# A change to a kernel

A Trainium2 kernel in Tile for eight cores. Each change is traced through the code before it is run; then its result is given, and at the end why.

## The inputs

From the reference program:

~~~python
D_MODEL = 1024
BATCH = 1
SEQ = 1024
DEPTH = 2
GRID_W = 64
CTX_LEN = 256
ROPE_BASE = 10000.0
A_HEADS = 4
A_DQK = D_MODEL // (8 * A_HEADS)
A_DV = 2 * A_DQK
A_WIDTH = A_HEADS * A_DV
A_QK = A_HEADS * 2 * A_DQK
Q_BLOCK = 128
B_HEADS = 4
B_DK = D_MODEL // (4 * B_HEADS)
B_DV = D_MODEL // (4 * B_HEADS)
B_WIDTH = B_HEADS * B_DV
B_QK = B_HEADS * B_DK
RET_CHUNK = 128
RET_LOG_GAMMA = tuple(math.log(1.0 - 2.0 ** (-5 - h)) for h in range(B_HEADS))
C_GROUPS = 4
C_WIDTH = D_MODEL // 4
C_GW = C_WIDTH // C_GROUPS
POOL_WINDOWS = (2, 4, 8, 16)
D_WIDTH = D_MODEL // 4
CONV_K = 31
MIX_WIDTH = A_WIDTH + B_WIDTH + C_WIDTH + D_WIDTH
D_FF = ((8 * D_MODEL + 3 * 256 - 1) // (3 * 256)) * 256
COL_SIZES = (A_QK, A_WIDTH, B_QK, B_WIDTH, A_QK, B_QK, B_WIDTH, B_WIDTH, C_WIDTH, 2 * D_WIDTH)
CTX_COLS = A_QK + A_WIDTH + B_QK + B_WIDTH
IN_COLS = sum(COL_SIZES)
kernel_name = 'hybrid_diffusion_parallel_groups'
_drawn_inputs = setup_float32
def setup_float32(seed: int = 0) -> dict:
    key = jax.random.key(0)
    ks = jax.random.split(key, 28)
    L, D = DEPTH, D_MODEL
    def nrm(k, shape, s):
        return jax.random.normal(k, shape, jnp.float32) * s
    def gain(k, shape):
        return 1.0 + 0.1 * jax.random.normal(k, shape, jnp.float32)
    return {
        'x': nrm(ks[0], (BATCH, SEQ, D), 1.0),
        'c': nrm(ks[1], (BATCH, D), 1.0),
        'ctx': nrm(ks[2], (BATCH, CTX_LEN, D), 1.0),
        'c_ctx': nrm(ks[3], (D,), 1.0),
        'w_ada': nrm(ks[4], (L, D, 6 * D), 0.5 * D ** -0.5),
        'b_ada': nrm(ks[5], (L, 6 * D), 0.02),
        'g_pre_mix': gain(ks[6], (L, D)),
        'g_post_mix': gain(ks[7], (L, D)),
        'g_pre_ffn': gain(ks[8], (L, D)),
        'g_post_ffn': gain(ks[9], (L, D)),
        'w_in': nrm(ks[10], (L, D, IN_COLS), D ** -0.5),
        'w_out': nrm(ks[11], (L, MIX_WIDTH, D), MIX_WIDTH ** -0.5),
        'lam_q1': nrm(ks[12], (L, A_DQK), 0.1),
        'lam_k1': nrm(ks[13], (L, A_DQK), 0.1),
        'lam_q2': nrm(ks[14], (L, A_DQK), 0.1),
        'lam_k2': nrm(ks[15], (L, A_DQK), 0.1),
        'g_subln': gain(ks[16], (L, A_DV)),
        'w_pool': nrm(ks[17], (L, C_GROUPS, C_GW, C_GW), C_GW ** -0.5),
        's_pool': 0.5 + 0.1 * jax.random.normal(ks[18], (L, C_WIDTH), jnp.float32),
        'conv_w': nrm(ks[19], (L, CONV_K, 1, D_WIDTH), CONV_K ** -0.5),
        'conv_b': nrm(ks[20], (L, D_WIDTH), 0.02),
        'conv_ln_g': gain(ks[21], (L, D_WIDTH)),
        'conv_ln_b': nrm(ks[22], (L, D_WIDTH), 0.02),
        'w_conv_out': nrm(ks[23], (L, D_WIDTH, D_WIDTH), D_WIDTH ** -0.5),
        'w_ffn_gate': nrm(ks[24], (L, D, D_FF), D ** -0.5),
        'w_ffn_up': nrm(ks[25], (L, D, D_FF), D ** -0.5),
        'w_ffn_down': nrm(ks[26], (L, D_FF, D), D_FF ** -0.5),
    }
def setup_float32(seed=0):
    import zlib
    import numpy as np
    out = dict(_drawn_inputs(seed))
    spreads = {}
    factors = {'lam_q1': 26.857,
     'lam_k1': 5.361,
     'lam_q2': 8.0,
     'lam_k2': 200.0,
     'conv_b': 8.0,
     'conv_ln_g': 2.724,
     'conv_ln_b': 35.899,
     'g_subln': 3.816,
     's_pool': 3.522}
    for name, (base, spread) in spreads.items():
        noise = np.random.default_rng([zlib.crc32(name.encode()), seed]).standard_normal(out[name].shape)
        drawn = base * np.exp(spread * noise) if base else spread * noise
        out[name] = jnp.asarray(drawn.astype(out[name].dtype))
    for name, factor in factors.items():
        out[name] = (out[name] * factor).astype(out[name].dtype)
    return out
def setup_inputs():
    return {k: jnp.asarray(v).astype(jnp.bfloat16) for k, v in setup_float32(0).items()}
~~~

## The kernel

This version passes the check below. Parts that the changes do not touch are left out, as marked.

~~~python
import math
import numpy as np
import concourse.bass as bass
import concourse.tile as tile
from concourse import mybir
F32 = mybir.dt.float32
BF16 = mybir.dt.bfloat16
ALU = mybir.AluOpType
ACTF = mybir.ActivationFunctionType
AX = mybir.AxisListType
RG = [list(range(8))]
P = 128
KT = 8
TL = 128
TC = 32
DFF = 2816
FT = 22
def input_shard_spec():
    return {"x": (None, ("core_a", "core_b", "hbm"), None)}
# ... lines 20 to 29 stand in the diff
    b = np.zeros((8, P, B_N), np.float32)
    def rope(d, t):
        nf = d // 4
        inv = np.float32(10000.0) ** (-np.arange(nf, dtype=np.float32) / np.float32(nf))
        row = (t // 64).astype(np.float32)
        col = (t % 64).astype(np.float32)
        ang = np.concatenate([row[:, None] * inv, col[:, None] * inv], -1)
        return np.cos(ang), np.sin(ang)
    def band(w, n, tin, tout):
        lo = np.clip(tout - w // 2, 0, n)
        hi = np.clip(tout + w - w // 2, 0, n)
        m = ((tin[:, None] >= lo[None]) & (tin[:, None] < hi[None]) & (tin[:, None] >= 0) & (tin[:, None] < n))
        m = m / (hi - lo)[None].astype(np.float64)
        return m - (tin[:, None] == tout[None])
# ... lines 44 to 54 stand in the diff
        cc = np.arange(128)[None]
        j = np.arange(128)
# ... lines 57 to 67 left out
        f[r, :, F_EPS] = 4e-6 / (dq * dq)
        f[r, :, F_HM + r % 2] = 1.0
# ... lines 70 to 94 stand in the diff
    V, S, G, T = nc.vector, nc.scalar, nc.gpsimd, nc.tensor
    out = outs[0]
    ftab, btab = _tables()
    ftab_d = nc.inline_tensor(ftab, name="ftab")
    btab_d = nc.inline_tensor(btab, name="btab")
    ident_d = nc.inline_tensor(_bf16(np.eye(P)), name="identb")
    identf_d = nc.inline_tensor(np.eye(P, dtype=np.float32), name="identf")
    pid = nc.sync.partition_id()
    pidv = nc.vector.partition_id()
    pidg = nc.gpsimd.partition_id()
    from contextlib import ExitStack
    with ExitStack() as es:
        es.enter_context(nc.allow_low_precision(reason="bf16 operands"))
        es.enter_context(nc.allow_non_contiguous_dma(reason="small tables"))
        per = es.enter_context(tc.tile_pool(name="per", bufs=1))
        wk = es.enter_context(tc.tile_pool(name="wk", bufs=1))
        wp = es.enter_context(tc.tile_pool(name="wp", bufs=8))
        ps = es.enter_context(tc.psum_pool(name="ps", bufs=2))
        def psm(shape, dt=F32):
            return ps.tile(shape, dt, name="m", tag="m", bufs=2)
        def pss(shape, dt=F32):
            return ps.tile(shape, dt, name="s", tag="s", bufs=3)
        ENG = {mybir.EngineType.PE, mybir.EngineType.DVE, mybir.EngineType.Activation, mybir.EngineType.SP}
        def after(inst, dep):
            tc.add_manual_dep(inst.ins, dep.ins.name, mybir.DependencyInfo(mybir.DependencyClass.Sync, mybir.DependencyReason.DATA), reason="stream gate")
# ... lines 120 to 131 left out
            return wp.tile([P, 4096], BF16, name=name, tag="w")
        wada = [ins["w_ada"][l].rearrange("(p k) c -> p k c", k=KT) for l in range(2)]
# ... lines 134 to 141 stand in the diff
        for b in range(2):
            nc.sync.dma_start(out=c_sb[16 * b:16 * b + 16, :], in_=ins["ctx"][0, bass.ds(pid * 16 + 128 * b, 16), :])
        ident = per.tile([P, P], BF16, name="ident")
        nc.scalar.dma_start(out=ident[:], in_=ident_d[:, :])
        identf = per.tile([P, P], F32, name="identf")
        VOFF = {}
# ... lines 148 to 161 left out
        V.memset(ones[:], 1.0 / 1024)
        ones4 = per.tile([P, 1], BF16, name="ones4")
# ... lines 164 to 169 stand in the diff
        S.activation(out=cth[:], in_=csv, func=ACTF.Tanh, scale=0.5)
        V.tensor_scalar(out=cth[:], in0=cth[:], scalar1=0.5, scalar2=0.5, op0=ALU.mult, op1=ALU.add)
        V.tensor_tensor(out=cs[:], in0=cth[:], in1=csv, op=ALU.mult)
        nc.scalar.dma_start(out=identf[:], in_=identf_d[:, :])
        for nm_, o, n in vlist:
# ... lines 175 to 189 stand in the diff
            wi = ins["w_in"][l].rearrange("(k p) c -> p k c", p=P)
            for j in range(j0, j1):
                n = 512 if j < 5 else 256
                t_ = wtile(f"win{l}_{j}")
# ... lines 194 to 229 left out
        ft = per.tile([P, F_N], F32, name="ft")
# ... lines 231 to 238 stand in the diff
            nc.sync.dma_start(out=lamr[:, i, :, :].rearrange("p l d -> p (l d)"),
                              in_=ins[nm_][:, :].rearrange("l d -> (l d)").unsqueeze(0).partition_broadcast(P))
# ... lines 241 to 249 left out
        wa1 = []
        o = 256
        for l, c0, n in ((0, 2048, 512), (1, 0, 256), (1, 2048, 512)):
# ... lines 253 to 275 stand in the diff
        nlam = per.tile([P, 2], F32, name="nlam")
        gsub = per.tile([P, 2, 64], F32, name="gsub")
        def small_vecs():
            pv = psm([P, 4, 32], BF16)
# ... lines 280 to 303 left out
        def build_diag(l, pieces=((0, 16), (16, 31))):
            dg = [wk.tile([P, 31, P], BF16, name="diag", tag="diag", bufs=2) for _ in range(2)]
            def piece(c_, j0, j1):
                V.tensor_tensor(out=dg[c_][:, j0:j1, :], in0=ident[:].unsqueeze(1).to_broadcast([P, j1 - j0, P]),
                                in1=cw[:, l, c_, j0:j1].unsqueeze(2).to_broadcast([P, j1 - j0, P]), op=ALU.mult)
# ... lines 309 to 315 stand in the diff
                T.transpose(px[:, k, :], x_sb[:, 128 * kk:128 * kk + 128], ident[:])
                T.transpose(pc[:, k, :], c_sb[:, 128 * kk:128 * kk + 128], ident[0:TC, 0:TC])
# ... lines 318 to 330 stand in the diff
            cvec = mv[:, l, 8 + 24 * which:16 + 24 * which, :]
            V.tensor_scalar(out=amod[:, l, which], in0=cvec, scalar1=1.0, scalar2=None, op0=ALU.add)
            g_ = vcol(("g_pre_mix", "g_pre_ffn")[which], l, 0, 8).unsqueeze(2).to_broadcast([P, KT, 2])
            V.tensor_tensor(out=amod[:, l, which], in0=amod[:, l, which], in1=g_, op=ALU.mult)
        def mk_g(l, which):
# ... lines 336 to 341 stand in the diff
            pr = alloc()
# ... lines 343 to 404 left out
        NQA, NQB, NKA, NKB, NVB, NVA = 0, 64, 128, 192, 256, 320
        recv = per.tile([P, 10, 392], BF16, name="recv")
        G.memset(recv[:], 0.0)
# ... lines 408 to 437 stand in the diff
        startup.__exit__(None, None, None)
        for l in range(2):
            last = l == 1
            nq = TL if last else 160
            w_in = w_in0 if l == 0 else w_in1
            with tc.manual_schedule(engines=ENG):
# ... lines 444 to 451 left out
                def ctx_chunks(js):
                    pm = psm([P, 512])
                    for k in range(KT):
                        for i, j in enumerate(js):
                            n = 512 if j < 5 else 256
                            T.matmul(pm[32 * i:32 * i + 32, 0:n], u[:, k, TL:160], w_in[j][:, k, :],
                                     start=(k == 0), stop=(k == KT - 1), tile_position=(0, 32 * i))
                    return [pm[32 * i:32 * i + 32, :] for i in range(len(js))]
                def hf64(ap):
                    return ap.rearrange("p (h f) -> p h f", f=64)
# ... lines 462 to 466 left out
                p01 = pss([P, 2, 512])
# ... lines 468 to 487 stand in the diff
                    G.memset(scv[:, :, 0, 0:NKA], 0.0)
# ... lines 489 to 494 stand in the diff
                gth = wk.tile([P, 512], F32, name="gth", tag="x")
# ... lines 496 to 498 left out
                with tc.collective(replica_groups=RG, shared_outs=[recv[:]], sems=1) as cc:
                    (rs,) = cc.sems
                    i1 = cc.remote_dma_broadcast_einops(recv[:, 2:10, 0:384], send[:], remote_sem=rs, rearrange="R p S f -> S p R f")
                    i2 = cc.remote_dma_broadcast_einops(recv[:, 0:2, 0:384], sendc[:], remote_sem=rs,
# ... lines 503 to 509 stand in the diff
                th = wk.tile([P, 256], F32, name="th", tag="c")
# ... lines 511 to 532 stand in the diff
                S.activation(out=gth[:], in_=p3[:], func=ACTF.Tanh, scale=0.5)
                g_ins = V.scalar_tensor_tensor(out=gate[:], in0=gth[:], scalar=1.0, in1=p3[:], op0=ALU.add, op1=ALU.mult)
# ... lines 535 to 547 stand in the diff
                if l == 0:
                    w_in1 = load_in(1)
                kws = wk.tile([P, 2, 1280], BF16, name="kws", tag="C")
                kw = kws[:, 0].rearrange("p (c b d) -> p c b d", c=2, b=10)
                scd = kws[:, 1].rearrange("p (b t) -> p b t", b=10)
# ... lines 553 to 601 left out
                def zinit(t_, n):
                    T.matmul(t_, zer[0:1, 0:P], zer[0:1, 0:n], start=True, stop=False, skip_group_check=True)
                class Attn:
                    def __init__(self, b0, nb, nkb):
                        self.b0, self.nb, self.nkb = b0, nb, nkb
                    def start(self, alloc=None):
                        self.po = (alloc or psm)([P, 2, self.nb, 65])
                        zinit(self.po[:].rearrange("p c b e -> p (c b e)"), 130 * self.nb)
                    def exp(self, j):
                        w = 128 * self.nb
                        self.pt = wk.tile([P, 2, 2, 256], BF16, name="pT", tag="pT", bufs=5)
                        sp = pss([P, 2, 512])
                        for i in range(2):
                            kb = 2 * j + i
                            for c_ in range(2):
                                T.matmul(sp[:, c_, w * i:w * i + w], kATa[64 * c_:64 * c_ + 64, 128 * kb:128 * kb + 128],
                                         qAT2[64 * c_:64 * c_ + 64, self.b0:self.b0 + self.nb, :].rearrange("p b t -> p (b t)"), start=True, stop=True)
                        S.activation(out=self.pt[:, :, :, 0:w], in_=sp[:, :, 0:2 * w].rearrange("p c (i t) -> p c i t", i=2), func=ACTF.Exp, scale=SCL)
                        return self.pt
                    def pv(self, j, pt):
                        for i in range(2):
                            kb = 2 * j + i
                            for c_ in range(2):
                                for b in range(self.nb):
                                    T.matmul(self.po[:, c_, b, :], pt[:, c_, i, 128 * b:128 * b + 128], recv[:, kb, NVA:NVA + 65],
                                             start=False, stop=(kb == self.nkb - 1), skip_group_check=True)
# ... lines 628 to 630 left out
                        t0 = wk.tile([P, 2, 64], F32, name="t0", tag="t0", bufs=2)
# ... lines 632 to 643 left out
                    def out2(self):
# ... lines 645 to 648 left out
                        for j in range(2):
                            if self.b0 == 4:
                                dst = send2c[:, j:j + 1, 0:64]
                            else:
                                dst = send2[:, 4 * j + self.b0:4 * j + self.b0 + nb, 0:64]
                            V.tensor_scalar(out=dst, in0=ab[:, 0:nb], scalar1=ft[:, F_HM + j:F_HM + j + 1], scalar2=None, op0=ALU.mult)
# ... lines 655 to 683 stand in the diff
                    n = min(4, 10 - g0)
                    sp = pss([P, 4, P])
                    for i in range(n):
                        T.matmul(sp[:, i, :], kBT[:, g0 + i, :], qBT[:, g0 + i, :], start=True, stop=True)
                    V.tensor_tensor(out=scd[:, g0:g0 + n, :], in0=sp[:, 0:n, :], in1=ft[:, F_DT:F_DT + P].unsqueeze(1).to_broadcast([P, n, P]), op=ALU.mult)
# ... lines 689 to 699 stand in the diff
                    V.tensor_reduce(out=yms[:, NB0:10], in_=ysq[:, NB0:10], axis=AX.X, op=ALU.add)
# ... lines 701 to 708 left out
                win = wk.tile([P, 2, 256], BF16, name="win", tag="win", bufs=1)
# ... lines 710 to 712 left out
                xa = wk.tile([P, 2, 160], F32, name="xa", tag="xa", bufs=1)
# ... lines 714 to 743 stand in the diff
                    pcv = box["pcv"]
# ... lines 745 to 780 left out
                def p_band():
                    pp = psm([P, 2, 160])
                    for g in range(4):
                        gs = slice(256 + 64 * g, 320 + 64 * g)
# ... lines 785 to 809 stand in the diff
                        fill.append(lambda c_=c_, j0=j0: c_diag(c_, j0, min(31, j0 + 8), False))
# ... lines 811 to 831 stand in the diff
                A0.start()
# ... lines 833 to 843 left out
                qneg(2, 2)
# ... lines 845 to 864 stand in the diff
                p4 = A1.exp(4)
# ... lines 866 to 883 stand in the diff
                    recv2c = per.tile([TC, 8, P], BF16, name="recv2c")
                    ro.append(recv2c[:])
                with tc.collective(replica_groups=RG, shared_outs=ro, sems=1) as cc:
                    (rs,) = cc.sems
                    tot = cc.remote_dma_broadcast_einops(recv2[:], send2[:], remote_sem=rs, rearrange="R p S f -> S p R f")
                    if not last:
# ... lines 890 to 910 stand in the diff
                    zinit(bk[:, 0:n, :].rearrange("p a b -> p (a b)"), 160 * n)
# ... lines 912 to 959 left out
                    sg = wk.tile([P, 3, 160], BF16, name="sg", tag="sg", bufs=2)
# ... lines 961 to 970 left out
        for hf in range(2):
# ... lines 972 to 977 left out
            with tc.collective(replica_groups=RG, shared_outs=[oall[:]], sems=1) as cc:
                (rs,) = cc.sems
                inc = cc.remote_dma_broadcast_einops(oall[:], ot[:, 512 * hf:512 * hf + 512], remote_sem=rs, repeat="R p f -> S p R f")
                cc.wait_inc(rs, inc, acquire=[oall[:]])
            nc.sync.dma_start(out=out[0].rearrange("(r p) f -> p r f", p=P)[:, :, 512 * hf:512 * hf + 512], in_=oall[:])
~~~

## The check

Each version is built for the chip and then run in the instruction-level simulator with its race detector on. The run must end, and the outputs must be finite and agree with the reference within bounds. A version can fail by a data race, a semaphore race, a deadlock, NaN or inf, wrong values, a read of memory that it has not written, or a refusal by the build. The simulator fills memory that was never written with NaN and refuses most reads of bytes that still belong to an earlier tile. Tile gives a tile its slot at its first write; tiles of one tag take their slots in the order in which the code first writes them, while other ready work may be reordered; a deadlock over slots is found when the kernel is built.

## Change 1, to the kernel above

~~~diff
--- before.py
+++ after.py
@@ -20,10 +20,8 @@
 def _bf16(a):
     import jax.numpy as jnp
     return np.asarray(jnp.asarray(np.asarray(a, np.float32)).astype(jnp.bfloat16))
-F_COSA, F_SINA, F_COSB, F_SINB, F_DT, F_WE, F_CD, F_EPS, F_HM, F_N = 0, 32, 64, 128, 192, 320, 322, 323, 324, 326
-B_BC, B_BL, B_BR = 0, 512, 1024
-B_CC, B_CL, B_CR, B_WL, B_WR = 1536, 1664, 1792, 1920, 2048
-B_SWL, B_SWR, B_N = 2176, 2208, 2240
+F_DT, F_WE, F_CD, F_EPS, F_HM, F_N = 0, 128, 130, 131, 132, 134
+B_BC, B_BH, B_BX, B_SEL, B_COSA, B_SINA, B_COSB, B_SINB, B_N = 0, 512, 1024, 1152, 1280, 1312, 1344, 1408, 1472
 WINS = (2, 4, 8, 16)
 def _tables():
     f = np.zeros((8, P, F_N), np.float32)
@@ -44,11 +42,11 @@
     for r in range(8):
         t = r * 128 + np.arange(128)
         c, s = rope(32, t)
-        f[r, :, F_COSA:F_COSA + 32] = np.concatenate([c, c], 1)
-        f[r, :, F_SINA:F_SINA + 32] = np.concatenate([-s, s], 1)
+        b[r, :, B_COSA:B_COSA + 32] = np.concatenate([c, c], 1)
+        b[r, :, B_SINA:B_SINA + 32] = np.concatenate([-s, s], 1)
         c, s = rope(64, t)
-        f[r, :, F_COSB:F_COSB + 64] = np.concatenate([c, c], 1)
-        f[r, :, F_SINB:F_SINB + 64] = np.concatenate([-s, s], 1)
+        b[r, :, B_COSB:B_COSB + 64] = np.concatenate([c, c], 1)
+        b[r, :, B_SINB:B_SINB + 64] = np.concatenate([-s, s], 1)
         h, bwd = r // 2, r % 2
         lg = math.log(1.0 - 2.0 ** (-5 - h))
         m = np.arange(128)[:, None]
@@ -70,25 +68,29 @@
         i16 = np.arange(16)
         for g, w in enumerate(WINS):
             b[r, :, B_BC + g * 128:B_BC + (g + 1) * 128] = band(w, 1024, t, t)
-            b[r, :16, B_BL + g * 128:B_BL + (g + 1) * 128] = band(w, 1024, r * 128 - 16 + i16, t)
-            b[r, :16, B_BR + g * 128:B_BR + (g + 1) * 128] = band(w, 1024, r * 128 + 128 + i16, t)
+            b[r, 0:16, B_BH + g * 128:B_BH + (g + 1) * 128] = band(w, 1024, r * 128 - 16 + i16, t)
+            b[r, 16:32, B_BH + g * 128:B_BH + (g + 1) * 128] = band(w, 1024, r * 128 + 128 + i16, t)
             for sg in range(2):
                 t0 = sg * 128 + 16 * r
-                rs = slice(16 * sg, 16 * sg + 16)
-                co = g * 32 + 16 * sg
-                b[r, rs, B_CC + co:B_CC + co + 16] = band(w, 256, t0 + i16, t0 + i16)
-                if r > 0:
-                    b[r, rs, B_CL + co:B_CL + co + 16] = band(w, 256, t0 - 16 + i16, t0 + i16)
-                if r < 7:
-                    b[r, rs, B_CR + co:B_CR + co + 16] = band(w, 256, t0 + 16 + i16, t0 + i16)
-            if r == 0:
-                b[r, 0:16, B_WL + g * 32 + 16:B_WL + g * 32 + 32] = band(w, 256, 112 + i16, 128 + i16)
-            if r == 7:
-                b[r, 16:32, B_WR + g * 32:B_WR + g * 32 + 16] = band(w, 256, 128 + i16, 112 + i16)
-        if r == 0:
-            b[r, 0:16, B_SWL + 16:B_SWL + 32] = np.eye(16)
-        if r == 7:
-            b[r, 16:32, B_SWR:B_SWR + 16] = np.eye(16)
+                rs = 16 * sg
+                co = B_BX + g * 32 + 16 * sg
+                b[r, 96 + rs:112 + rs, co:co + 16] = band(w, 256, t0 + i16, t0 + i16)
+                for base, dt_ in ((32, -16), (64, 16)):
+                    src = t0 + dt_
+                    if 0 <= src < 256:
+                        row = base + 16 * (src // 128)
+                        b[r, row:row + 16, co:co + 16] = band(w, 256, src + i16, t0 + i16)
+        b[r, 0:16, B_SEL:B_SEL + 16] = np.eye(16)
+        b[r, 16:32, B_SEL + 16:B_SEL + 32] = np.eye(16)
+        for sg in range(2):
+            t0 = sg * 128 + 16 * r
+            co = B_SEL + 32 + 48 * sg
+            b[r, 96 + 16 * sg:112 + 16 * sg, co + 16:co + 32] = np.eye(16)
+            for base, dt_, k_ in ((32, -16, 0), (64, 16, 32)):
+                src = t0 + dt_
+                if 0 <= src < 256:
+                    row = base + 16 * (src // 128)
+                    b[r, row:row + 16, co + k_:co + k_ + 16] = np.eye(16)
     return f, _bf16(b)
 def kernel(tc: tile.TileContext, ins: dict, outs: list) -> None:
     nc = tc.nc
@@ -134,8 +136,8 @@
         wa = wtile("wa0")
         wa0 = wa[:, 0:2048].rearrange("p (k c) -> p k c", k=KT)
         nc.sync.dma_start(out=wa0, in_=wada[0][:, :, bass.ds(pid * 256, 256)])
-        brow = per.tile([2, 1536], BF16, name="brow")
-        nc.sync.dma_start(out=brow[:, 0:256], in_=ins["b_ada"][0:1, bass.ds(pid * 256, 256)].partition_broadcast(2))
+        brow = per.tile([1, 1536], BF16, name="brow")
+        nc.sync.dma_start(out=brow[:, 0:256], in_=ins["b_ada"][0:1, bass.ds(pid * 256, 256)])
         x_sb = wk.tile([P, 1024], BF16, name="x_sb", tag="x")
         nc.sync.dma_start(out=x_sb[:], in_=ins["x"][0])
         c_sb = wk.tile([TC, 1024], BF16, name="c_sb", tag="c")
@@ -164,6 +166,8 @@
         V.memset(ones4[:], 1.0 / 256)
         zer = per.tile([1, 640], BF16, name="zer")
         V.memset(zer[:], 0.0)
+        one2 = per.tile([1, 2], BF16, name="one2")
+        V.memset(one2[:], 1.0)
         cs = per.tile([P, KT, 2], BF16, name="cs")
         cth = per.tile([P, KT, 2], F32, name="cth")
         csv = cs_raw[:].rearrange("p v k -> p k v")
@@ -175,15 +179,16 @@
             nc.scalar.dma_start(out=vrow[o:o + 2 * n, :], in_=ins[nm_][:, :].rearrange("l (r q) -> (l r) q", q=P))
         def mod_mm(w_ap, n, bo, dst):
             pm = psm([2, 512])
+            T.matmul(pm[:, 0:n], one2[:], brow[:, bo:bo + n], start=True, stop=False)
             for k in range(KT):
-                T.matmul(pm[:, 0:n], cs[:, k, :], w_ap[:, k, :], start=(k == 0), stop=(k == KT - 1))
-            return V.tensor_tensor(out=dst, in0=pm[:, 0:n], in1=brow[:, bo:bo + n], op=ALU.add)
+                T.matmul(pm[:, 0:n], cs[:, k, :], w_ap[:, k, :], start=False, stop=(k == KT - 1))
+            return S.copy(out=dst, in_=pm[:, 0:n])
         mrow0 = per.tile([2, 256], F32, name="mrow0")
         mod0 = mod_mm(wa0, 256, 0, mrow0[:])
-        mall0 = wk.tile([2, 8, 256], F32, name="mall0", tag="A")
+        mall0 = wk.tile([16, 2, P], F32, name="mall0", tag="A")
         with tc.collective(replica_groups=RG, shared_outs=[mall0[:]], sems=1) as cc:
             (rs,) = cc.sems
-            inc = cc.remote_dma_broadcast_einops(mall0[:], mrow0[:], remote_sem=rs, repeat="R p f -> S p R f")
+            inc = cc.remote_dma_broadcast_einops(mall0[:], mrow0[:], remote_sem=rs, repeat="R v (t q) -> S (R t) v q", sizes={"t": 2})
             cc.wait_inc(rs, inc, acquire=[mall0[:]])
         def load_in(l, j0=0, j1=6, gate=None, split=False):
             res = []
@@ -231,8 +236,8 @@
         bt = per.tile([P, B_N], BF16, name="bt")
         w_in0 = load_in(0, 0, 1, gate=mod0, split=True)
         nc.sync.dma_start(out=ft[:], in_=ftab_d[bass.ds(pid, 1), :, :].rearrange("o p f -> (o p) f"))
+        nc.sync.dma_start(out=bt[:], in_=btab_d[bass.ds(pid, 1), :, :].rearrange("o p f -> (o p) f"))
         w_in0 += load_in(0, 1, 6)
-        nc.sync.dma_start(out=bt[:], in_=btab_d[bass.ds(pid, 1), :, :].rearrange("o p f -> (o p) f"))
         lamr = per.tile([P, 4, 2, 32], BF16, name="lamr")
         gsr = per.tile([P, 2, 64], BF16, name="gsr")
         for i, nm_ in enumerate(("lam_q1", "lam_k1", "lam_q2", "lam_k2")):
@@ -253,23 +258,21 @@
             t_ = wtile(f"wa{l}_{c0}")
             ap = t_[:, 0:8 * n].rearrange("p (k c) -> p k c", k=KT)
             nc.sync.dma_start(out=ap, in_=wada[l][:, :, bass.ds(pid * n + c0, n)])
-            nc.sync.dma_start(out=brow[:, o:o + n], in_=ins["b_ada"][l:l + 1, bass.ds(pid * n + c0, n)].partition_broadcast(2))
+            nc.sync.dma_start(out=brow[:, o:o + n], in_=ins["b_ada"][l:l + 1, bass.ds(pid * n + c0, n)])
             wa1.append((ap, n, o))
             o += n
         mrow1 = wk.tile([2, 1280], F32, name="mrow1", tag="tmpn")
-        mall1 = nc.dram_tensor("mall1", [8, 2, 1280], F32)
         mchunk = per.tile([80, 2, P], F32, name="mchunk")
-        def mod2():
-            o = 0
-            for ap, n, bo in wa1:
-                mod_mm(ap, n, bo, mrow1[:, o:o + n])
-                o += n
-            with tc.collective(replica_groups=RG, shared_outs=[mall1[:, :, :]], sems=1) as cc:
-                (rs,) = cc.sems
-                inc = cc.remote_dma_broadcast_einops(mall1[:, :, :], mrow1[:], remote_sem=rs, repeat="R p f -> S R p f")
-                cc.wait_inc(rs, inc, acquire=[mall1[:, :, :]])
-            for v in range(2):
-                nc.gpsimd.dma_start(out=mchunk[:, v, :], in_=mall1[:, v, :].rearrange("r (t q) -> r t q", q=P))
+        mo = [0]
+        def mod2_piece():
+            ap, n, bo = wa1.pop(0)
+            mod_mm(ap, n, bo, mrow1[:, mo[0]:mo[0] + n])
+            mo[0] += n
+            if not wa1:
+                with tc.collective(replica_groups=RG, shared_outs=[mchunk[:]], sems=1) as cc:
+                    (rs,) = cc.sems
+                    inc = cc.remote_dma_broadcast_einops(mchunk[:], mrow1[:], remote_sem=rs, repeat="R v (t q) -> S (R t) v q", sizes={"t": 10})
+                    cc.wait_inc(rs, inc, acquire=[mchunk[:]])
         vt = per.tile([P, 80], F32, name="vt")
         cw = per.tile([P, 2, 2, 31], BF16, name="cw")
         hlb = per.tile([P, 2, 4], F32, name="hlb")
@@ -309,7 +312,7 @@
             return dg, [lambda c_=c_, a=a, b=b: piece(c_, a, b) for c_ in range(2) for a, b in pieces]
         hT = per.tile([P, KT, 160], F32, name="hT")
         for half in range(2):
-            px = psm([P, 4, P], BF16)
+            px = pss([P, 4, P], BF16)
             pc = psm([P, 4, TC], BF16)
             for k in range(4):
                 kk = 4 * half + k
@@ -318,13 +321,11 @@
             V.tensor_copy(out=hT[:, 4 * half:4 * half + 4, 0:TL], in_=px[:])
             S.copy(out=hT[:, 4 * half:4 * half + 4, TL:160], in_=pc[:])
         mv = per.tile([P, 2, 48, 2], F32, name="mv")
-        def mod_T(src, c0, nch, dst):
-            pm = psm([P, 256])
-            for R in range(8):
-                for t_ in range(nch):
-                    i = R * nch + t_
-                    T.matmul(pm[:, 2 * i:2 * i + 2], src[:, R, c0 + 128 * t_:c0 + 128 * t_ + 128], identf[0:2, 0:2], start=True, stop=True)
-            V.tensor_copy(out=dst, in_=pm[:, 0:16 * nch].rearrange("p (i v) -> p i v", v=2))
+        def mod_T():
+            pm = pss([P, 2, 16])
+            for v in range(2):
+                T.transpose(pm[:, v, :], mall0[:, v, :], identf[0:16, 0:16])
+                V.tensor_copy(out=mv[:, 0, 0:16, v], in_=pm[:, v, :])
         amod = per.tile([P, 2, 2, KT, 2], F32, name="amod")
         gmod = per.tile([P, 2, 2, KT, 2], F32, name="gmod")
         def mk_a(l, which):
@@ -336,6 +337,21 @@
             gv = mv[:, l, 16 + 24 * which:24 + 24 * which, :]
             g_ = vcol(("g_post_mix", "g_post_ffn")[which], l, 0, 8).unsqueeze(2).to_broadcast([P, KT, 2])
             V.tensor_tensor(out=gmod[:, l, which], in0=gv, in1=g_, op=ALU.mult)
+        def mv_prep():
+            pm1 = psm([P, 2, 80])
+            for v in range(2):
+                T.transpose(pm1[:, v, :], mchunk[:, v, :], identf[0:80, 0:80])
+                pmr = pm1[:, v, :].rearrange("p (r t) -> p r t", t=10)
+                V.tensor_copy(out=mv[:, 0, 16:48, v].rearrange("p (r t) -> p r t", t=4), in_=pmr[:, :, 0:4])
+                V.tensor_copy(out=mv[:, 1, 0:16, v].rearrange("p (r t) -> p r t", t=2), in_=pmr[:, :, 4:6])
+                V.tensor_copy(out=mv[:, 1, 16:48, v].rearrange("p (r t) -> p r t", t=4), in_=pmr[:, :, 6:10])
+            mk_g(0, 0)
+            mk_a(0, 1)
+            mk_g(0, 1)
+            mk_a(1, 0)
+            mk_g(1, 0)
+            mk_a(1, 1)
+            mk_g(1, 1)
         nhalf = per.tile([P, 16], F32, name="nhalf")
         V.memset(nhalf[:], -0.5)
         def rstd_parts(sq, n, TT, eps, wc, alloc):
@@ -408,30 +424,34 @@
         G.memset(recv[:, :, 384:385], 1.0)
         kATa = per.tile([P, 1280], BF16, name="kATa")
         G.memset(kATa[:], 1.0)
+        hxp = per.tile([P, 512], BF16, name="hxp")
+        G.memset(hxp[:], 0.0)
         qpad = per.tile([P, 5, P], BF16, name="qpad")
         G.memset(qpad[:], 0.0)
         ctr = per.tile([P, 2, P], BF16, name="ctr")
         V.tensor_scalar(out=ctr[:, 0, :], in0=ident[:], scalar1=-1.0 / 256, scalar2=None, op0=ALU.add)
         V.memset(ctr[:, 1, :], -1.0 / 256)
-        def rope_evac(src, nb, half, co, si, dst):
+        def rope_evac(src, nb, half, co, si, dst, E):
             d = 2 * half
-            x4 = src.rearrange("p (n h f) -> p n h f", h=2, f=half)
-            x3 = src.rearrange("p (n d) -> p n d", d=d)
-            sb = ft[:, si:si + d].rearrange("p (h f) -> p h f", h=2)
+            xb = wk.tile([P, 256], BF16, name="rxb", tag="rxb", bufs=2)
+            S.copy(out=xb[:], in_=src)
+            x4 = xb[:].rearrange("p (n h f) -> p n h f", h=2, f=half)
+            x3 = xb[:].rearrange("p (n d) -> p n d", d=d)
+            sb = bt[:, si:si + d].rearrange("p (h f) -> p h f", h=2)
             t1 = wk.tile([P, 256], BF16, name="rt1", tag="rt1", bufs=2)
             t2 = wk.tile([P, 256], BF16, name="rt2", tag="rt2", bufs=2)
             t2v = t2[:].rearrange("p (n h f) -> p n h f", h=2, f=half)
-            V.tensor_tensor(out=t1[:].rearrange("p (n d) -> p n d", d=d), in0=x3, in1=ft[:, co:co + d].unsqueeze(1).to_broadcast([P, nb, d]), op=ALU.mult)
+            E.tensor_tensor(out=t1[:].rearrange("p (n d) -> p n d", d=d), in0=x3, in1=bt[:, co:co + d].unsqueeze(1).to_broadcast([P, nb, d]), op=ALU.mult)
             for h in range(2):
-                V.tensor_tensor(out=t2v[:, :, h, :], in0=x4[:, :, 1 - h, :], in1=sb[:, h, :].unsqueeze(1).to_broadcast([P, nb, half]), op=ALU.mult)
-            V.tensor_tensor(out=dst, in0=t1[:].rearrange("p (h f) -> p h f", f=64), in1=t2[:].rearrange("p (h f) -> p h f", f=64), op=ALU.add)
+                E.tensor_tensor(out=t2v[:, :, h, :], in0=x4[:, :, 1 - h, :], in1=sb[:, h, :].unsqueeze(1).to_broadcast([P, nb, half]), op=ALU.mult)
+            E.tensor_tensor(out=dst, in0=t1[:].rearrange("p (h f) -> p h f", f=64), in1=t2[:].rearrange("p (h f) -> p h f", f=64), op=ALU.add)
         SCL = 32.0 ** -0.5
         def mods():
             small_vecs()
             vt_vecs()
             hlb_vecs()
             diag_pieces[0]()
-            mod_T(mall0, 0, 2, mv[:, 0, 0:16, :])
+            mod_T()
             mk_a(0, 0)
         diag, diag_pieces = build_diag(0)
         u = norm_mod(0, 0, 160, mid=mods)
@@ -468,20 +488,19 @@
                 lat_chunk(0, p01[:, 0])
                 lat_chunk(1, p01[:, 1])
                 p23 = pss([P, 2, 512])
-                rope_evac(p01[:, 0, 0:256], 8, 16, F_COSA, F_SINA, sv[:, :, 0, NKA:NKA + 64])
+                if l == 0:
+                    lam_vecs()
+                rope_evac(p01[:, 0, 0:256], 8, 16, B_COSA, B_SINA, sv[:, :, 0, NKA:NKA + 64], V)
                 S.copy(out=sv[:, :, 0, NVA:NVA + 64], in_=hf64(p01[:, 0, 256:512]))
+                rope_evac(p01[:, 1, 0:256], 4, 32, B_COSB, B_SINB, sv[:, :, 0, NKB:NKB + 64], G)
                 lat_chunk(2, p23[:, 0])
-                rope_evac(p01[:, 1, 0:256], 4, 32, F_COSB, F_SINB, sv[:, :, 0, NKB:NKB + 64])
                 center(p01[:, 1, 256:512], sv[:, :, 0, NVB:NVB + 64], P, "mv4")
+                pc = ctx_chunks([0, 1] if last else [0, 1, 2, 3])
+                rope_evac(p23[:, 0, 0:256], 8, 16, B_COSA, B_SINA, sv[:, :, 0, NQA:NQA + 64], V)
                 V.tensor_copy(out=sv[:, :, 1, NKA:384], in_=sv[:, :, 0, NKA:384])
-                if l == 0:
-                    diag_pieces[1]()
-                pc = ctx_chunks([0, 1] if last else [0, 1, 2, 3])
-                rope_evac(p23[:, 0, 0:256], 8, 16, F_COSA, F_SINA, sv[:, :, 0, NQA:NQA + 64])
-                rope_evac(p23[:, 0, 256:512], 4, 32, F_COSB, F_SINB, sv[:, :, 0, NQB:NQB + 64])
+                rope_evac(p23[:, 0, 256:512], 4, 32, B_COSB, B_SINB, sv[:, :, 0, NQB:NQB + 64], V)
                 V.tensor_copy(out=sv[:, :, 1, 0:NKA], in_=sv[:, :, 0, 0:NKA])
                 S.copy(out=scv[:, :, 0, NKA:NKA + 64], in_=hf64(pc[0][:, 0:256]))
-                S.copy(out=scv[:, :, 0, NVA:NVA + 64], in_=hf64(pc[0][:, 256:512]))
                 S.copy(out=scv[:, :, 0, NKB:NKB + 64], in_=hf64(pc[1][:, 0:256]))
                 center(pc[1][:, 256:512], scv[:, :, 0, NVB:NVB + 64], TC, "mvc")
                 if last:
@@ -489,6 +508,7 @@
                 else:
                     S.copy(out=scv[:, :, 0, NQA:NQA + 64], in_=hf64(pc[2][:, 0:256]))
                     S.copy(out=scv[:, :, 0, NQB:NQB + 64], in_=hf64(pc[2][:, 256:512]))
+                S.copy(out=scv[:, :, 0, NVA:NVA + 64], in_=hf64(pc[0][:, 256:512]))
                 V.tensor_copy(out=scv[:, :, 1, :], in_=scv[:, :, 0, :])
                 gate = wk.tile([P, 512], BF16, name="gate", tag="gate", bufs=1)
                 gatec = wk.tile([TC, 512], BF16, name="gatec", tag="gatec", bufs=1)
@@ -503,7 +523,7 @@
                                                         rearrange="R (b p) S f -> S (R p) b f", sizes={"b": 2})
                     cc.wait_inc(rs, i1 + i2, acquire=[recv[:]])
                 hp = wk.tile([P, 512], BF16, name="hp", tag="hp", bufs=1)
-                hpc = wk.tile([TC, 512], BF16, name="hpc", tag="hpc", bufs=1)
+                hx = hxp
                 p45 = pss([P, 2, 512])
                 lat_chunk(4, p45[:, 0])
                 lat_chunk(5, p45[:, 1])
@@ -511,22 +531,22 @@
                 S.activation(out=th[:], in_=p45[:, 1, 0:256], func=ACTF.Tanh, scale=0.5)
                 V.scalar_tensor_tensor(out=hp[:, 0:256], in0=th[:], scalar=1.0, in1=p45[:, 0, 256:512], op0=ALU.add, op1=ALU.mult)
                 S.copy(out=hp[:, 256:512], in_=p45[:, 0, 0:256])
-                edge = wk.tile([96, 10, 512], BF16, name="edge", tag="A")
-                G.memset(edge[:, 0:1, :], 0.0)
-                G.memset(edge[:, 9:10, :], 0.0)
-                EF, EL, EC = edge[0:16], edge[32:48], edge[64:96]
+                edge = wk.tile([64, 10, 512], BF16, name="edge", tag="A")
+                EE, EC = edge[0:32], edge[32:64]
+                G.memset(edge[0:32, 1:2, :], 0.0)
+                G.memset(edge[0:32, 8:9, :], 0.0)
                 if not last:
                     pc2 = ctx_chunks([4, 5])
                     thc = wk.tile([TC, 256], F32, name="thc", tag="thc", bufs=1)
                     S.activation(out=thc[:], in_=pc2[1][:, 0:256], func=ACTF.Tanh, scale=0.5)
-                    V.scalar_tensor_tensor(out=hpc[:, 0:256], in0=thc[:], scalar=1.0, in1=pc2[0][:, 256:512], op0=ALU.add, op1=ALU.mult)
-                    S.copy(out=hpc[:, 256:512], in_=pc2[0][:, 0:256])
+                    V.scalar_tensor_tensor(out=hx[96:128, 0:256], in0=thc[:], scalar=1.0, in1=pc2[0][:, 256:512], op0=ALU.add, op1=ALU.mult)
+                    S.copy(out=hx[96:128, 256:512], in_=pc2[0][:, 0:256])
                 with tc.collective(replica_groups=RG, shared_outs=[edge[:]], sems=1) as cc:
                     (rs,) = cc.sems
-                    tot = cc.remote_dma_broadcast_einops(EF[:, 1:9, :], hp[0:16, :], remote_sem=rs, repeat="R p f -> S p R f")
-                    tot += cc.remote_dma_broadcast_einops(EL[:, 1:9, :], hp[112:128, :], remote_sem=rs, repeat="R p f -> S p R f")
+                    tot = cc.remote_dma_broadcast_einops(EE[0:16, 2:10, :], hp[112:128, :], remote_sem=rs, repeat="R p f -> S p R f")
+                    tot += cc.remote_dma_broadcast_einops(EE[16:32, 0:8, :], hp[0:16, :], remote_sem=rs, repeat="R p f -> S p R f")
                     if not last:
-                        tot += cc.remote_dma_broadcast_einops(EC[:, 1:9, :], hpc[:], remote_sem=rs, repeat="R p f -> S p R f")
+                        tot += cc.remote_dma_broadcast_einops(EC[:, 0:8, :], hx[96:128, :], remote_sem=rs, repeat="R p f -> S p R f")
                     cc.wait_inc(rs, tot, acquire=[edge[:]])
                 p3 = psm([P, 512])
                 lat_chunk(3, p3)
@@ -535,13 +555,6 @@
                 if l == 0:
                     diag_pieces[2]()
                     diag_pieces[3]()
-                if l == 0:
-                    mod2()
-                    lam_vecs()
-                hl = wk.tile([16, 512], BF16, name="hl", tag="hl", bufs=1)
-                hr = wk.tile([16, 512], BF16, name="hr", tag="hr", bufs=1)
-                hcl = wk.tile([TC, 512], BF16, name="hcl", tag="hcl", bufs=1)
-                hcr = wk.tile([TC, 512], BF16, name="hcr", tag="hcr", bufs=1)
                 w_out = load_rows("w_out", l, 8, gate=g_ins)
                 w_gu = load_gu(l)
                 w_dn = load_rows("w_ffn_down", l, FT)
@@ -655,29 +668,28 @@
                 ford = list(range(10))
                 bord = [1, 0] + list(range(9, 1, -1))
                 NB0 = 2 if last else 0
-                def ret_trk():
-                    pt = pss([P, 10, P], BF16)
-                    for b in range(10):
-                        T.transpose(pt[0:64, b, :], recv[:, b, NKB:NKB + 64], ident[:])
-                    S.copy(out=kBT, in_=pt[0:64])
-                def ret_trq():
-                    pt = pss([P, 10, P], BF16)
-                    for b in range(NB0, 10):
-                        T.transpose(pt[0:64, b, :], recv[:, b, NQB:NQB + 64], ident[:])
-                    S.copy(out=qBT[:, NB0:10], in_=pt[0:64, NB0:10])
+                def ret_tr(dst, col, b0):
+                    for a in range(b0, 10, 5):
+                        n = min(5, 10 - a)
+                        pt = psm([P, 5, P], BF16)
+                        for i in range(n):
+                            T.transpose(pt[0:64, i, :], recv[:, a + i, col:col + 64], ident[:])
+                        S.copy(out=dst[:, a:a + n], in_=pt[0:64, 0:n])
                 st = wk.tile([64, 10, 64], F32, name="st", tag="sq", bufs=1)
                 stm = wk.tile([64, 2, 10, 64], BF16, name="stm", tag="u", bufs=1)
                 def ret_pk():
-                    pk = pss([P, 16, 64])
-                    for s_ in range(10):
-                        T.matmul(pk[0:64, s_, :], kw[:, 0, ford[s_], :], recv[:, ford[s_], NVB:NVB + 64], start=True, stop=False)
-                        T.matmul(pk[0:64, s_, :], kw[:, 1, bord[s_], :], recv[:, bord[s_], NVB:NVB + 64], start=False, stop=True)
-                    return pk
+                    pka, pkb = psm([P, 8, 64]), psm([P, 1, 64])
+                    for s_ in range(9):
+                        o_ = pka[0:64, s_, :] if s_ < 8 else pkb[0:64, 0, :]
+                        T.matmul(o_, kw[:, 0, ford[s_], :], recv[:, ford[s_], NVB:NVB + 64], start=True, stop=False)
+                        T.matmul(o_, kw[:, 1, bord[s_], :], recv[:, bord[s_], NVB:NVB + 64], start=False, stop=True)
+                    return pka, pkb
                 def ret_scan(pk):
-                    V.tensor_copy(out=st[:, 0, :], in_=pk[0:64, 0, :])
+                    pka, pkb = pk
+                    V.tensor_copy(out=st[:, 0, :], in_=pka[0:64, 0, :])
                     for i in range(1, 9):
                         V.scalar_tensor_tensor(out=st[:, i, :], in0=st[:, i - 1, :], scalar=ft[0:64, F_CD:F_CD + 1],
-                                               in1=pk[0:64, i, :], op0=ALU.mult, op1=ALU.add)
+                                               in1=pka[0:64, i, :] if i < 8 else pkb[0:64, 0, :], op0=ALU.mult, op1=ALU.add)
                     for j in range(2):
                         V.tensor_scalar(out=stm[:, j, 0:9], in0=st[:, 0:9], scalar1=ft[0:64, F_HM + j:F_HM + j + 1], scalar2=None, op0=ALU.mult)
                 def ret_sc(g0):
@@ -689,11 +701,15 @@
                 def ret_out():
                     nb = 10 - NB0
                     yr = pss([P, 16, 64])
+                    yf = yr[:].rearrange("p a b -> p (a b)")
+                    zinit(yf[:, 64 * NB0:512], 512 - 64 * NB0)
+                    zinit(yf[:, 512:640], 128)
                     for b in range(NB0, 10):
-                        T.matmul(yr[:, b, :], scd[:, b, :], recv[:, b, NVB:NVB + 64], start=True, stop=False)
+                        T.matmul(yr[:, b, :], scd[:, b, :], recv[:, b, NVB:NVB + 64], start=False, stop=False, skip_group_check=True)
+                    for b in range(NB0, 10):
                         ops = [(j, od.index(b) - 1) for j, od in enumerate((ford, bord)) if od.index(b) > 0]
                         for n_, (j, s_) in enumerate(ops):
-                            T.matmul(yr[:, b, :], qBT[:, b, :], stm[:, j, s_, :], start=False, stop=(n_ == len(ops) - 1))
+                            T.matmul(yr[:, b, :], qBT[:, b, :], stm[:, j, s_, :], start=False, stop=(n_ == len(ops) - 1), skip_group_check=True)
                     ysq = wk.tile([P, 10, 64], BF16, name="ysq", tag="qATm", bufs=1)
                     yms = wk.tile([P, 10], F32, name="yms", tag="yms", bufs=1)
                     S.activation(out=ysq[:, NB0:10], in_=yr[:, NB0:10, :], func=ACTF.Square)
@@ -714,30 +730,20 @@
                 thv = wk.tile([P, 2, 160], F32, name="thv", tag="thv", bufs=1)
                 sc = wk.tile([P, 2, 160], BF16, name="sc", tag="scc", bufs=1)
                 dT = wk.tile([P, 2, 160], BF16, name="dT", tag="dT", bufs=1)
-                hcw = [EC[:, 8, :], EC[:, 1, :]]
                 box = {}
                 def c_halo():
-                    G.tensor_copy(out=hl[:], in_=EL[:, bass.ds(pidg, 1), :].rearrange("p o f -> p (o f)"))
-                    G.tensor_copy(out=hr[:], in_=EF[:, bass.ds(pidg + 2, 1), :].rearrange("p o f -> p (o f)"))
+                    G.tensor_copy(out=hx[0:32], in_=EE[:, bass.ds(pidg + 1, 1), :].rearrange("p o f -> p (o f)"))
                     if not last:
-                        G.tensor_copy(out=hcl[:], in_=EC[:, bass.ds(pidg, 1), :].rearrange("p o f -> p (o f)"))
-                        G.tensor_copy(out=hcr[:], in_=EC[:, bass.ds(pidg + 2, 1), :].rearrange("p o f -> p (o f)"))
+                        G.tensor_copy(out=hx[32:64], in_=EC[:, bass.ds((pidg + 7) % 8, 1), :].rearrange("p o f -> p (o f)"))
+                        G.tensor_copy(out=hx[64:96], in_=EC[:, bass.ds((pidg + 1) % 8, 1), :].rearrange("p o f -> p (o f)"))
                 def c_win():
                     pw = psm([P, 2, 256])
                     for c_ in range(2):
                         cs_ = slice(128 * c_, 128 * c_ + 128)
-                        T.matmul(pw[:, c_, 0:16], hl[:, cs_], ident[0:16, 0:16], start=True, stop=True)
                         T.matmul(pw[:, c_, 16:144], hp[:, cs_], ident[:], start=True, stop=True)
-                        T.matmul(pw[:, c_, 144:160], hr[:, cs_], ident[0:16, 0:16], start=True, stop=True)
-                        if not last:
-                            cv = pw[:, c_, 160:256].rearrange("p (b s) -> p b s", b=2)
-                            T.matmul(cv[:, :, 0:16], hcl[:, cs_], ident[0:32, 0:32], start=True, stop=False)
-                            T.matmul(cv[:, :, 0:16], hcw_s[0][:, cs_], bt[0:32, B_SWL:B_SWL + 32], start=False, stop=True)
-                            T.matmul(cv[:, :, 16:32], hpc[:, cs_], ident[0:32, 0:32], start=True, stop=True)
-                            T.matmul(cv[:, :, 32:48], hcr[:, cs_], ident[0:32, 0:32], start=True, stop=False)
-                            T.matmul(cv[:, :, 32:48], hcw_s[1][:, cs_], bt[0:32, B_SWR:B_SWR + 32], start=False, stop=True)
-                    wn = 160 if last else 256
-                    S.copy(out=win[:, :, 0:wn], in_=pw[:, :, 0:wn])
+                        T.matmul(pw[:, c_, 0:16], hx[:, cs_], bt[:, B_SEL:B_SEL + 16], start=True, stop=True)
+                        T.matmul(pw[:, c_, 144:256], hx[:, cs_], bt[:, B_SEL + 16:B_SEL + 128], start=True, stop=True)
+                    S.copy(out=win[:], in_=pw[:])
                 def c_diag(c_, j0, j1, ctx):
                     if c_ == 0 and j0 == 0 and not ctx:
                         box["pcv"] = psm([P, 2, 160])
@@ -785,25 +791,16 @@
                         o_ = pp[64 * (g % 2):64 * (g % 2) + 64, g // 2, :]
                         b0 = 128 * g
                         T.matmul(o_[:, 0:TL], hp[:, gs], bt[:, B_BC + b0:B_BC + b0 + 128], start=True, stop=False)
-                        T.matmul(o_[:, 0:TL], hl[:, gs], bt[0:16, B_BL + b0:B_BL + b0 + 128], start=False, stop=False)
-                        T.matmul(o_[:, 0:TL], hr[:, gs], bt[0:16, B_BR + b0:B_BR + b0 + 128], start=False, stop=True)
+                        T.matmul(o_[:, 0:TL], hx[:, gs], bt[:, B_BH + b0:B_BH + b0 + 128], start=False, stop=True)
                         if not last:
-                            b1 = 32 * g
-                            for i, (lh, bo) in enumerate(((hpc[:, gs], B_CC), (hcl[:, gs], B_CL), (hcr[:, gs], B_CR), (hcw_s[0][:, gs], B_WL), (hcw_s[1][:, gs], B_WR))):
-                                T.matmul(o_[:, TL:160], lh, bt[0:32, bo + b1:bo + b1 + 32], start=(i == 0), stop=(i == 4))
+                            T.matmul(o_[:, TL:160], hx[:, gs], bt[:, B_BX + 32 * g:B_BX + 32 * g + 32], start=True, stop=True)
                     S.copy(out=dT[:, :, 0:nq], in_=pp[:, :, 0:nq])
                 def p_mix():
                     py = psm([P, 2, 160])
                     for t_ in range(2):
                         T.matmul(py[:, t_, 0:nq], wpl[:, l, t_, :], dT[:, t_, 0:nq], start=True, stop=True)
                         S.activation(out=yT[:, 4 + t_, 0:nq], in_=py[:, t_, 0:nq], func=ACTF.Copy, scale=vcol("s_pool", l, t_))
-                if not last:
-                    hcwt = wk.tile([TC, 2, 512], BF16, name="hcw", tag="hcw", bufs=1)
-                    hcw_s = [hcwt[:, 0, :], hcwt[:, 1, :]]
                 c_halo()
-                if not last:
-                    for j in range(2):
-                        G.tensor_copy(out=hcw_s[j], in_=hcw[j])
                 fill = [c_win]
                 for c_ in range(2):
                     for j0 in range(0, 31, 8):
@@ -811,21 +808,28 @@
                     if not last:
                         fill.append(lambda c_=c_: c_diag(c_, 0, 31, True))
                 fill += [c_bias, p_band, c_center, p_mix, c_rstd, c_mul, c_silu, c_pw2]
+                if l == 0:
+                    fill.insert(len(fill) - 2, mv_prep)
                 fill.reverse()
                 def fl(n=1):
                     for _ in range(n):
                         if fill:
                             fill.pop()()
                 A0, A1, AC = Attn(0, 2, 10), Attn(2, 2, 10), Attn(4, 1, 2)
+                if not last:
+                    mod2_piece()
                 maxblk(0, 0)
-                ret_trk()
+                ret_tr(kBT, NKB, 0)
                 maxblk(0, 1)
-                ret_trq()
+                ret_tr(qBT, NQB, NB0)
                 maxblk(1, 0)
+                if not last:
+                    mod2_piece()
                 pk = ret_pk()
                 maxblk(1, 1)
                 if not last:
                     maxctx()
+                    mod2_piece()
                 qneg(0, 2)
                 qfin([0, 1] if last else [0, 1, 4])
                 ret_scan(pk)
@@ -845,20 +849,27 @@
                 qfin([2, 3])
                 ret_sc(NB0)
                 A0.pv(4, prev)
+                if not last:
+                    pC = AC.exp(0)
                 A0.out1()
+                ret_sc(NB0 + 4)
                 fl()
                 p0 = A1.exp(0)
-                ret_sc(NB0 + 4)
-                p1 = A1.exp(1)
+                if not last:
+                    AC.start(pss)
+                    AC.pv(0, pC)
+                    AC.out1()
                 if NB0 + 8 < 10:
                     ret_sc(NB0 + 8)
+                p1 = A1.exp(1)
                 A1.start()
                 A1.pv(0, p0)
                 fl()
                 p2 = A1.exp(2)
+                A0.out2()
                 yr, yms = ret_out()
-                A0.out2()
                 A1.pv(1, p1)
+                fl()
                 p3_ = A1.exp(3)
                 fl()
                 A1.pv(2, p2)
@@ -866,18 +877,13 @@
                 fl()
                 A1.pv(3, p3_)
                 if not last:
-                    pC = AC.exp(0)
+                    AC.out2()
                 ret_out2(yr, yms)
+                fl()
                 A1.pv(4, p4)
                 A1.out1()
-                if not last:
-                    AC.start(pss)
-                    AC.pv(0, pC)
-                    AC.out1()
                 fl()
                 A1.out2()
-                if not last:
-                    AC.out2()
                 recv2 = wk.tile([P, 8, P], BF16, name="recv2", tag="recv2")
                 ro = [recv2[:]]
                 if not last:
@@ -890,21 +896,6 @@
                         tot += cc.remote_dma_broadcast_einops(recv2c[:], send2c[:], remote_sem=rs, rearrange="R (S p) b f -> S (b p) R f", sizes={"p": 16})
                     cc.wait_inc(rs, tot, acquire=ro)
                 fl(99)
-                if l == 0:
-                    pm1 = psm([P, 2, 80])
-                    for v in range(2):
-                        T.transpose(pm1[:, v, :], mchunk[:, v, :], identf[0:80, 0:80])
-                        pmr = pm1[:, v, :].rearrange("p (r t) -> p r t", t=10)
-                        V.tensor_copy(out=mv[:, 0, 16:48, v].rearrange("p (r t) -> p r t", t=4), in_=pmr[:, :, 0:4])
-                        V.tensor_copy(out=mv[:, 1, 0:16, v].rearrange("p (r t) -> p r t", t=2), in_=pmr[:, :, 4:6])
-                        V.tensor_copy(out=mv[:, 1, 16:48, v].rearrange("p (r t) -> p r t", t=4), in_=pmr[:, :, 6:10])
-                    mk_g(0, 0)
-                    mk_a(0, 1)
-                    mk_g(0, 1)
-                    mk_a(1, 0)
-                    mk_g(1, 0)
-                    mk_a(1, 1)
-                    mk_g(1, 1)
                 mgroups = [(0, 3), (3, 3), (6, 2)]
                 bks = [psm([P, 3, 160]), psm([P, 3, 160]), pss([P, 3, 160])]
                 for bk, (m0, n) in zip(bks, mgroups):
~~~

### Trace

1. The hunks in order.
 - Tables: the rope columns move from `ft` to `bt`; B_BH, B_BX and B_SEL are new.
 - `brow` becomes [1,1536]; `one2` is added; `mod_mm` adds the bias by a K=1 matmul and evacuates on ACT.
 - `mall0` becomes [16,2,128]; the `bt` load moves earlier; `mod2` becomes three `mod2_piece` calls landing directly in `mchunk`.
 - `px` moves to tag s; `mod_T` uses transposes; `mv_prep` is new.
 - `hxp` is new; `rope_evac` goes through a bf16 `rxb` and takes an engine.
 - Projection section: `lam_vecs()` moves up, a `diag_pieces[1]()` call goes, and evacuations are reordered.
 - `edge` becomes [64,10,512] with EE and EC; `hl/hr/hcl/hcr/hpc/hcw` go.
 - Retention: `ret_tr`, two tag-m tiles in `ret_pk`, zero-initialised `yr`.
 - `c_halo` writes `hx`, `c_win` and `p_band` read it; the fill list and attention order change.

2. Tables. Does row selection match `hx`? `c_halo` puts core r-1's 32 context rows at 32:64 and core r+1's at 64:96; the core's own rows sit at 96:128. For r=0, sg=1: t0=128, src=112, row=32+16*0=32, core (0+7)%8=7, whose segment 0 begins at 112. It matches. For r=3, sg=0: src=32, row 32, core 2, whose segment 0 begins at 32. For r=7, sg=0: src=128, row=64+16=80, core 0, segment 1. It matches. B_SEL needs 16+16+48+48=128 columns, and 1152+128=1280=B_COSA. The end is 1408+64=1472=B_N. Closed.

3. Modulation. `one2` [1,2] against `brow` [1,n] opens the bank with `start=True`; the eight later matmuls have `start=False`, so one group accumulates. The brow offsets are 256, 768 and 1024, ending at 1536; the mrow1 offsets are 0, 512 and 768, ending at 1280. `mchunk` row 10R+t agrees with `t=10` in `mv_prep`. `mall0` row 2R+t holds chunk 2R+t, and `mod_T` writes it to `mv[:, 0, 0:16, v]`. How the einops helper splits `(R t)` when v is the source partition is not printed; the Trainium skill's page "DMA: Bandwidth & Descriptors" warns of partition steps in later dimensions, so this stays unproved without counting as a fault.

4. Rope. Does GpSimd touch PSUM? `S.copy(out=xb[:], in_=src)` reads PSUM on ACT; E then reads `xb`, `bt`, `t1` and `t2`, all SBUF. That is legal under the rule on the Trainium skill's page "PSUM — Partial Sum Buffer" that GpSimd has no PSUM access. `bt` is loaded before use and the tile tracks the dependence. With bufs=2, call 4 takes slots that an earlier call has finished with; call 2 waits for nothing from call 4. Closed.

5. Edge. `EE[0:16, 2:10]` receives R at slot R+2; slot r+1 holds R=r-1, and slot 1 is zero for r=0. `EE[16:32, 0:8]` holds R at slot R; slot r+1 is core r+1, and slot 8 is zero for r=7. The memsets of slots 1 and 8 cover all 32 rows and overlap remote destinations: rows 16:32 of slot 1 and rows 0:16 of slot 8. Could a peer land first? The memsets stand before the collective, `shared_outs=[edge[:]]` covers the same bytes, and peers wait for its ready signals. Slots 0 (rows 0:16) and 9 (rows 16:32) are never read, since the index runs 1 to 8. Closed.

6. `hx`. `G.memset(hxp[:], 0.0)` covers all rows before the full-K matmuls. In layer 1 rows 32:128 keep layer 0's finite values, multiplied by zero rows of B_BH and B_SEL[0:32]; `win` columns 160:256 are filled but serve only the context. Closed.

7. Retention. `pka` is 8*64*4=2048 bytes, one bank; `pkb` another. Each group is closed before the next opens. `ret_scan` uses s=0..8. In `yr`, `zinit` opens columns 64*NB0:512 and 512:640, two banks, and every later matmul has `start=False`; no second `start=True` clears bits. Closed.

8. Do `pka` and `pkb` block the third `mod2_piece`? They take both tag-m slots, and `psm([2,512])` comes before `ret_scan(pk)`. The PE then waits for DVE's scan, behind `qneg(0, 2)` and `qfin(...)`. If a DVE instruction there needs a later PE transpose, a cycle forms. Those bodies are left out, so the suspicion stays open.

9. The removed call. `build_diag(l, pieces=((0, 16), (16, 31)))` returns lambdas in the order c_=0 taps 0:16, c_=0 taps 16:31, c_=1 taps 0:16, c_=1 taps 16:31. So `diag_pieces[1]` is the sole writer of `dg[0][:, 16:31, :]`. The earlier text called piece 0 in `mods()`, piece 1 with
`if l == 0: diag_pieces[1]()` in the projection section, and pieces 2 and 3 after the gate. The diff deletes the piece 1 call.

10. Is it called again under another line? The added lines hold `lam_vecs()`, `mod2_piece()` and `mv_prep`, and no `diag_pieces[1]`. `mods()` still shows only `diag_pieces[0]()`; the later block still shows `[2]` and `[3]`. The left-out lines are the same before and after; a second call there would have written the same bytes twice, and no printed line shows one.

11. Are those taps read in layer 0? The fill list has `for c_ in range(2): for j0 in range(0, 31, 8)` with `c_diag(c_, j0, min(31, j0 + 8), False)`. For c_=0 the trips are 0:8, 8:16, 16:24 and 24:31, plus `c_diag(0, 0, 31, True)`. The first two trips read piece 0's bytes. The third begins at tap 16, and nothing has written taps 16 to 30 of that tile. The inside of `c_diag` is partly left out, but `diag` is built for these taps of the convolution. The tile is [P,31,P] under tag "diag" with bufs=2, one slot per channel half, so nothing else fills the region under that name.

12. Among the remaining reorderings: `AC` now starts between `A0.out1()` and `A1.start()` with `pss`, and `mv_prep` enters the fill list before `c_silu`, after the pieces that fill `mchunk`. Neither shows a fault in the printed lines.

13. Weighing. The slot wait of step 8 hangs on unseen code. The missing piece of step 9 is met on every schedule and every core: layer 0's depthwise convolution reads fifteen taps of diagonal weights that were never written. A NaN further on would only be its consequence. The forecast is a failure by a read of unwritten memory.

Verdict before the run: it reads memory that it has not written, or goes out of bounds (chance of passing: 6 in 100).

### Result

The version read memory that it had not written, or went out of bounds.

~~~text
concourse.bass_interp.WorkerFailure: Worker process crashed during simulation: 1 (exit code 1), 2 (exit code 1), 3 (exit code 1), 4 (exit code 1), 5 (exit code 1), 6 (exit code 1), 7 (exit code 1), 8 (exit code 1)
Worker 1 raised RuntimeError: Attempt to read data for sbuf tensor diag_264 (id: 57) accessed memory that's uninitialized
(The other workers' errors are in this exception's `raised`, and on stderr.)
~~~

## Trying a fix

Steps 9 to 11 found this fault. Worker 1's `diag_264` (id 57) is a tile of tag "diag", and the uninitialized bytes are layer 0's taps 16 to 30 of `dg[0]`. A repair must call `diag_pieces[1]` once before the fill list reads them.

~~~diff
--- before.py
+++ after.py
@@ -554,4 +554,5 @@
                 g_ins = V.scalar_tensor_tensor(out=gate[:], in0=gth[:], scalar=1.0, in1=p3[:], op0=ALU.add, op1=ALU.mult)
                 if l == 0:
+                    diag_pieces[1]()
                     diag_pieces[2]()
                     diag_pieces[3]()
~~~

All four pieces now run before the first `c_diag`, so both halves have taps 0 to 30 written. The new call writes a tile that already holds its slot and needs no further space. The build finished, so step 8's slot cycle did not close. What remains is a fault behind the stopped run: a value error or a race around `mchunk`, `hx` or `edge`. The traced index arithmetic speaks against these. Chance of passing: 85 in 100.

The patched version passed the check.

The run confirms the cure: with `diag_pieces[1]()` called once after `g_ins`, the check ends with agreeing outputs. It settles step 8's doubt in the simulator but was not a run on a chip. That the bytes read were taps 16 to 30 of `dg[0]` is an inference from the code, since the message names only the tensor. Of the change only the removal of that call is taken back, with the call now at a later place. Beside `diag_pieces[0]()` in `mods()` would also do, by the code.

## Why change 1 failed

The stated check decides the case: it fails a version that reads memory it has not written. Before the change, the `diag_pieces[1]()` call in the projection section, under `if l == 0:`, wrote the missing range.

The result on a chip would be wrong too: by the code, the layer-0 convolution would use whatever bytes that SBUF slot held as fifteen taps of weights for half the channels. A chip was not run.

The trace in hindsight. The forecast was right, by the true cause. Steps 9 to 11 decided it: the order of the pieces, the search for another call, and the trips of `c_diag`. Step 11 rested in part on the left-out inside of `c_diag`; the message confirms that a `diag` tile was read unwritten, and the patched version, which differs by one call, passes.

Step 3 left the partition split of `(R t)` open and step 8 left a tag-m cycle open, its `qneg` and `qfin` bodies being left out. Both pieces of code stand unchanged in the patched version, which was built and ran to the end with agreeing outputs, so the check settles both doubts: step 8's slot cycle in the build, step 3's split in the simulator. The trace named no second fault, and the run showed none.

To carry over. When a change moves or deletes calls from a list of deferred writers, tick off every index of the list against the remaining calls, then match each piece's range to the loop that reads the tile.
